# A change to a kernel

A Trainium2 kernel in raw Bass. Each change is traced through the code before it is run; then its result is given, and at the end why.

## The inputs

From the reference program:

~~~python
D_MODEL = 1024
BATCH = 1
SEQ = 256
DEPTH = 2
HEAD_DIM = 64
FOX_HEADS = 4
NSA_HEADS = 6
NSA_KV_HEADS = 2
DSA_HEADS = 6
MIX_WIDTH = (FOX_HEADS + NSA_HEADS + DSA_HEADS) * HEAD_DIM
ROPE_THETA = 10000.0
Q_BLOCK = 128
NSA_Q_BLOCK = 64
CMP_LEN = 32
CMP_STRIDE = 16
CMP_HIDDEN = 2 * HEAD_DIM
SEL_BLOCK = 64
SEL_TOPN = 16
WINDOW = 512
IDX_HEADS = 4
IDX_DIM = 64
DSA_TOPK = 256
N_EXPERTS = 64
N_GROUPS = 8
TOPK_GROUPS = 4
MOE_TOPK = 8
EXPERT_DIM = 256
SHARED_DIM = 256
ROUTED_SCALE = 2.5
MOE_BLOCK = 256
ALPHA = (2 * DEPTH) ** 0.25
BETA = (8 * DEPTH) ** -0.25
LN_EPS = 1e-5
NEG = -1e30
FORCE = 1e6
N_IN = sum(width for _, width in SEGMENTS)
kernel_name = 'hybrid_fox_nsa_dsa_moe_deepnorm'
_drawn_inputs = setup_inputs
def setup_inputs(seed: int = 0) -> dict:
    key = jax.random.key(seed)
    ks = jax.random.split(key, 24)
    def nrm(k, shape, scale):
        return jax.random.normal(k, shape, jnp.float32) * scale
    L = DEPTH
    return {
        'x': nrm(ks[0], (BATCH, SEQ, D_MODEL), 1.0),
        'w_in': nrm(ks[1], (L, D_MODEL, N_IN), D_MODEL ** -0.5),
        'fox_forget_bias': 3.0 + nrm(ks[2], (L, FOX_HEADS), 0.5),
        'cmp_pos_k': nrm(ks[3], (L, CMP_LEN, HEAD_DIM), 0.1),
        'cmp_w1_k': nrm(ks[4], (L, CMP_LEN * HEAD_DIM, CMP_HIDDEN), (CMP_LEN * HEAD_DIM) ** -0.5),
        'cmp_w2_k': nrm(ks[5], (L, CMP_HIDDEN, HEAD_DIM), CMP_HIDDEN ** -0.5),
        'cmp_pos_v': nrm(ks[6], (L, CMP_LEN, HEAD_DIM), 0.1),
        'cmp_w1_v': nrm(ks[7], (L, CMP_LEN * HEAD_DIM, CMP_HIDDEN), (CMP_LEN * HEAD_DIM) ** -0.5),
        'cmp_w2_v': nrm(ks[8], (L, CMP_HIDDEN, HEAD_DIM), CMP_HIDDEN ** -0.5),
        'w_out': nrm(ks[9], (L, MIX_WIDTH, D_MODEL), MIX_WIDTH ** -0.5 * BETA),
        'ln1_g': 1.0 + nrm(ks[10], (L, D_MODEL), 0.01),
        'ln1_b': nrm(ks[11], (L, D_MODEL), 0.01),
        'w_router': nrm(ks[12], (L, D_MODEL, N_EXPERTS), D_MODEL ** -0.5),
        'b_router': nrm(ks[13], (L, N_EXPERTS), 0.01),
        'w_gate': nrm(ks[14], (L, N_EXPERTS, D_MODEL, EXPERT_DIM), D_MODEL ** -0.5),
        'w_up': nrm(ks[15], (L, N_EXPERTS, D_MODEL, EXPERT_DIM), D_MODEL ** -0.5),
        'w_down': nrm(ks[16], (L, N_EXPERTS, EXPERT_DIM, D_MODEL), EXPERT_DIM ** -0.5 * BETA),
        'ws_gate': nrm(ks[17], (L, D_MODEL, SHARED_DIM), D_MODEL ** -0.5),
        'ws_up': nrm(ks[18], (L, D_MODEL, SHARED_DIM), D_MODEL ** -0.5),
        'ws_down': nrm(ks[19], (L, SHARED_DIM, D_MODEL), SHARED_DIM ** -0.5 * BETA),
        'ln2_g': 1.0 + nrm(ks[20], (L, D_MODEL), 0.01),
        'ln2_b': nrm(ks[21], (L, D_MODEL), 0.01),
    }
def setup_inputs(seed=0):
    import zlib
    import numpy as np
    out = dict(_drawn_inputs(seed))
    spreads = {}
    factors = {'cmp_pos_k': 4.265}
    for name, (base, spread) in spreads.items():
        noise = np.random.default_rng([zlib.crc32(name.encode()), seed]).standard_normal(out[name].shape)
        drawn = base * np.exp(spread * noise) if base else spread * noise
        out[name] = jnp.asarray(drawn.astype(out[name].dtype))
    for name, factor in factors.items():
        out[name] = (out[name] * factor).astype(out[name].dtype)
    return out
~~~

## The kernel

This version passes the check below. Parts that the changes do not touch are left out, as marked.

~~~python
import numpy as np
import concourse.bass as bass
from concourse import mybir
from contextlib import ExitStack
F32 = mybir.dt.float32
F32R = mybir.dt.float32r
BF16 = mybir.dt.bfloat16
I32 = mybir.dt.int32
ALU = mybir.AluOpType
ACT = mybir.ActivationFunctionType
AX = mybir.AxisListType.X
P = 128
DEPTH, D, T = 2, 1024, 256
TT = T // P
KD = D // P
HD = 64
FOX, NSA, GRP, DSA, IDX = 4, 6, 2, 6, 4
REP = NSA // GRP
SCALE = HD ** -0.5
PIECE = 256
N_IN_PIECES, N_OUT_PIECES = 11, 4
CROWS = 32
FROWS = 32
RING = 5
STREAM = [("in", c) for c in range(7)] + [("cmp", 0), ("cmp", 1)] + [("in", c) for c in range(7, 11)] + [("out", n) for n in range(4)]
SPLIT_IN = [n for n, (what, c) in enumerate(STREAM) if what == "in" and c >= 2]
SPLIT_OUT = [n for n, (what, c) in enumerate(STREAM) if what == "out"]
SPLIT = SPLIT_IN + SPLIT_OUT
# ... lines 29 to 35 stand in the diff
CPAIRS = CMP_LEN // 2
TOPK = min(256, T // 4)
NE, EF = 64, 256
NGRP = 8
MOE_TOPK = 8
TOPK_GROUPS = 4
PAIRS = NE // 2
SLOTS = 32
PAIR = 2 * SLOTS
SLOT_COLS = TT * 6 + 2
ROUNDS = P // SLOTS
SHARED_FROM, SHARED_TO = 13, 23
SHARED_AT = {**{SHARED_FROM + n: ("up", 2 + n // TT, n % TT) for n in range(4)},
             **{SHARED_FROM + 5 + n: ("down", n % 2, n // 2) for n in range(4)}}
UPS_DONE = {SHARED_FROM + n: n + 1 for n in range(4)}
EW = KD * 2 * EF + (EF // P) * D
EGU = KD * 2 * EF
QUARTERS, HALVES = 4, 2
CHUNKS = QUARTERS + HALVES
LOADS = CHUNKS // 2
ROOMS, LAST_ROOM = 8, 7
def room_of(k):
    return k % ROOMS if k < LOADS * PAIRS - 1 else 0
IN_TWO = [k for k in range(LOADS * PAIRS) if room_of(k) == LAST_ROOM or k in (0, 3, 8, 9, 10, 11, 12, 13, LOADS * PAIRS - 1)]
ROUTED_SCALE = 2.5
ALPHA = (2 * DEPTH) ** 0.25
LN_EPS = 1e-5
NEG = -1e30
TAKEN = -3.0e38
BIG = 3.0e38
ROPE_PIECES = (0, 1, 7, 8, 9, 10)
TURNED = (0, 1, 3, 7, 8, 9, 10)
COLUMN_MAJOR = (4, 5)
PLAIN = (2, 3, 4, 5, 6)
TILE_OF = {0: 0, 7: 8, 8: 10, 9: 14, 10: 12}
T_IQ, T_IK, T_DK, T_FQ, T_FK, T_NQ, T_KS, T_DQ, T_KW = 0, 2, 3, 4, 6, 8, 11, 12, 15
V_W, V_D, V_MISC, V_S, V_F = 0, 128, 192, 218, 346
VCOLS = 602
M_F, M_G, M_W = V_MISC, V_MISC + 4, V_MISC + 22
UNITS = ([("fox", 0, 0), ("fox", 1, 1)]
         + [(k, 2 + r, r) for r in range(REP) for k in ("slc", "win")]
         + [("dsa", 5 + i, i) for i in range(3)])
NU = len(UNITS)
TURNS = []
for _u, (_k, _o, _r) in enumerate(UNITS):
    TURNS.append(("unit", _u))
    if _k == "win":
        TURNS.append(("cmp", _r))
LATE = 7
SINGLE = 5
HEADS_BEFORE = {0: 3, 1: 7, 2: 9, 5: 10}
TURN_OF_UNIT = {u: v for v, (k, u) in enumerate(TURNS) if k == "unit"}
class Order:
    def __init__(self, eng, sem):
        self.eng, self.sem, self.n = eng, sem, 0
    def mark(self, ins):
        self.n += 1
        ins.then_inc(self.sem, 1)
    def link(self, ins):
        self.mark(ins)
        self.eng.wait_ge(self.sem, self.n)
    def settle(self):
        if self.n:
            self.eng.wait_ge(self.sem, self.n)
    def restart(self):
        self.settle()
        self.eng.sem_clear(self.sem)
        self.n = 0
def build(nc, x, x_t, first, pieces, rows, small, moe_w, ws, router, lnw, consts, out):
    ctx = ExitStack()
    with ctx:
        at = [(nc.sbuf_base + 63) // 64 * 64]
        def place(name, shape, dt=F32, where=None):
            size = int(np.prod(shape[1:])) * (2 if dt == BF16 else 4)
            size = (size + 31) // 32 * 32
            start = at[0] if where is None else where[0]
            t = nc.alloc_sbuf_tensor_at(name, shape, dt, offset=start)
            if where is None:
                at[0] += size
            else:
# ... lines 116 to 163 left out
        ln_s = place("ln_s", [P, TT, 24])
# ... lines 165 to 175 left out
        own_number = misc_c[:, TT * 16 + TT + P + 4:]
# ... lines 177 to 287 left out
        main, overs = Sweep("main_", PAIRS), [Sweep(f"over{l}_", 0) for l in range(DEPTH)]
# ... lines 289 to 291 left out
        hi_ready, lo_dve, lo_pool = sem("piece_hi_ready", len(SPLIT)), sem("piece_lo_by_vector", len(LO_VECTOR)), sem("piece_lo_by_gpsimd", len(LO_POOL))
# ... lines 293 to 308 left out
        def parts_ready(eng, n):
            if n in LO_VECTOR:
                eng.wait_ge(*at(lo_dve, LO_VECTOR.index(n) + 1))
# ... lines 312 to 358 left out
        with nc.Block() as block:
            @block.sync
            def _(sp):
# ... lines 362 to 478 left out
            def _(pe):
                for layer in range(DEPTH):
# ... lines 481 to 672 left out
                    def keep_clock(count):
                        for _ in range(count):
# ... lines 675 to 768 left out
                    def out_early(count):
                        for _ in range(count):
# ... lines 771 to 810 left out
                    def gates_on(count):
                        for _ in range(count):
# ... lines 813 to 969 left out
            def _(act):
                own = Order(act, act_own)
                for layer in range(DEPTH):
                    here[0] = layer
                    over = overs[layer]
                    def deviation(count, tiles, layers_back=0):
                        act.wait_ge(*at(ln_var, count, layers_back))
                        for t in tiles:
                            act.activation(ln_s[:, t, 19:20], ln_s[:, t, 15:16], ACT.Sqrt).then_inc(ln_rs, 1)
                    def read_plain(c):
                        for t in range(TT):
# ... lines 981 to 990 left out
                            elif c == 4:
                                act.activation(qkT[:, T_FQ + t, :], ps, ACT.Copy, scale=SCALE).then_inc(out_act, 1)
                            else:
                                act.copy(qkT[:, T_FK + t, :], ps).then_inc(out_act, 1)
                    def read_turned(c):
                        for t in range(TT):
# ... lines 997 to 1005 left out
                            elif c in TILE_OF:
                                n = TILE_OF[c]
                                src = b[:, 0:2 * P].rearrange("p (a c) -> p a c", a=2)
                                if c in (7, 10):
                                    own.mark(act.activation(qkT[:, n:n + 2, cols], src, ACT.Copy, scale=SCALE))
                                elif c in (8, 9):
                                    own.mark(act.activation(qkT[:, n, cols], src[:, 0], ACT.Copy, scale=SCALE))
# ... lines 1013 to 1015 left out
                            if c in (1, 3):
                                kv, o = (0, P) if c == 1 else (1, 0)
                                lo = 1 if t == 0 else 0
                                for g in range(GRP):
                                    own.mark(act.copy(cmpT[0:HD, kv, g, cols], b[halves[g], o:o + P]))
                                    own.mark(act.copy(cmpT[HD:P, kv, g, t * P + lo - 1:(t + 1) * P - 1], b[halves[g], o + lo:o + P]))
                            own.settle()
                            act.nop().then_inc(turned_out, 1)
                    def relu_dots(i):
                        act.wait_ge(*at(dots, i + 1))
                        if i == 1:
                            act.wait_ge(*at(dots_free, 2))
                        for h in range(2):
                            act.activation(rtmp[:, h, :], bank[6 + h][:, 0:3 * P], ACT.Relu).then_inc(dots_out, 1)
                    def misc():
                        own.settle()
                        act.wait_ge(*at(out_act, 2))
                        for t in range(TT):
                            act.activation(gates[:, t, :], vbuf[:, t, M_G:M_G + 18], ACT.Exp, scale=-1.0).then_inc(gate_exp, 1)
                        act.wait_ge(*at(fabs, 1))
                        own.link(act.activation(fz[:, 2, :], fz[:, 1, :], ACT.Exp, scale=-1.0))
                        act.activation(fz[:, 3, :], fz[:, 2, :], ACT.Ln, bias=1.0).then_inc(fln, 1)
                    def fox_rows_out():
                        act.wait_ge(*at(cum, 1))
                        act.wait_ge(*at(dots_free, 4))
                        if layer == 0:
                            act.wait_ge(once, 16 * 4)
                        for j in range(2):
                            act.activation(c_rows[:, j, :], bank[6][:, 0:T], ACT.Identity, scale=row_mix[:, 2 * j:2 * j + 1],
                                           bias=row_mix[:, 2 * j + 1:2 * j + 2]).then_inc(c_ready, 1)
                    def split_hi(n):
                        act.wait_ge(*at(piece_ld[n % RING], piece_count(n)))
                        hi_free(act, n)
                        act.copy(flat_piece(hi_of(n)), flat_piece(piece[n % RING])).then_inc(hi_ready, 1)
                    def split_last_hi(half):
                        n, cols = SPLIT_OUT[3], slice(half * SLOT // 8, (half + 1) * SLOT // 8)
                        act.wait_ge(*at(piece_ld[n % RING], piece_count(n)))
                        hi_free(act, n)
                        own.mark(act.copy(flat_piece(hi_of(n))[:, cols], flat_piece(piece[n % RING])[:, cols]))
                        if half:
                            own.settle()
                            act.nop().then_inc(hi_ready, 1)
                    if layer == 0:
                        for g in range(2):
                            first_half(act, 0, g)
                    else:
                        act.activation(ln_s[:, 0, 22:23], own_number[:, 0:1], ACT.Sqrt)
                        act.wait_ge(*at(main.dn, 2 * PAIRS, 1))
                        deviation(3, (0,), 1)
                        split_hi(2)
                        copy_xT(act, 4, 0, (bank[4], bank[5]), 1)
                        deviation(4, (1,), 1)
                        split_hi(3)
                        copy_xT(act, 4, 1, (bank[6], bank[7]), 1)
                    for g in range(2):
                        if layer == 0:
                            act.wait_ge(x_ld[g], 16)
                        else:
                            act.wait_ge(*at(xt_sb, 7 + g, 1))
                        act.copy(x_hi[:, 4 * g:4 * g + 4, :], xT[:, 4 * g:4 * g + 4, :]).then_inc(xhi_ready, 1)
                    if layer == 0:
                        split_hi(2)
                        split_hi(3)
                    read_turned(0)
                    split_hi(4)
                    if layer:
                        split_hi(5)
                    read_plain(2)
                    read_turned(1)
                    if not layer:
                        split_hi(5)
                    misc()
                    read_plain(3)
                    split_hi(6)
                    relu_dots(0)
                    read_plain(4)
                    relu_dots(1)
                    read_turned(3)
                    split_hi(9)
                    read_plain(5)
# ... lines 1096 to 1102 stand in the diff
                            act.wait_ge(*at(pt_ps, TURN_OF_UNIT[u - 2] + 1))
                        for h in range(2):
                            for q, (a, w) in enumerate(((0, P), (P, 2 * P))):
                                c = 2 * h + q
                                own.mark(act.activation(prob[:, u % 2, h, a:a + w], bank[score_bank(u) + h][:, a:a + w], ACT.Exp,
                                                        bias=sm_neg[:, u % 2, c:c + 1], accum_out=sm_sum[:, u % 2, c:c + 1]))
                        own.settle()
                        act.nop().then_inc(e_ready, 1)
                    def heads_out(v):
                        what, u = TURNS[v]
                        kind, o, _ = UNITS[u] if what == "unit" else ("cmp", 2 + u, 0)
                        if kind in ("fox", "dsa", "cmp"):
                            act.wait_ge(*at(pv, v + 1))
                            act.copy(xT[:, o, :], head_out(o)).then_inc(o_sb, 1)
                    def probs_out(v):
                        what, u = TURNS[v]
                        act.wait_ge(*at(pt_ps, v + 1))
                        if v >= 2:
                            act.wait_ge(*at(pv, v - 1))
                        if what == "unit":
                            own.mark(act.copy(probT[v % 2][:, :, :], banks[:, 4:6, 0:3 * P]))
                        else:
                            own.mark(act.copy(probT[v % 2][0:NC, :, :].rearrange("p h c -> p (h c)")[:, 0:2 * T], bank[4][0:NC, :]))
# ... lines 1126 to 1131 stand in the diff
                    act.activation(hgelu[:, 1, :], hgelu[:, 1, :], ACT.Exp, scale=1.0).then_inc(gelu_e, 1)
                    split_hi(SPLIT_OUT[0])
                    exps(1)
                    heads_out(0)
                    read_turned(7)
                    act.wait_ge(*at(hg_ps, 1))
                    act.copy(hgT[:, :], bank[7][:, P:P + 2 * CROWS]).then_inc(hg_sb, 1)
                    probs_out(1)
                    act.wait_ge(*at(kv_ps, 1))
                    act.copy(kcT[:, 0:NC], bank[6][:, 0:NC]).then_inc(kv_sb, 1)
                    act.copy(vc_sb[0:NC, :, :], bank[6][0:NC, 64:64 + P].rearrange("p (g c) -> p g c", g=GRP)).then_inc(kv_sb, 1)
                    split_hi(SPLIT_OUT[1])
                    heads_out(1)
                    read_turned(8)
                    exps(2)
                    read_turned(9)
                    act.wait_ge(*at(sc_sub, 1))
                    act.activation(pc[:, :, :, 0:NC], pc[:, :, :, 0:NC], ACT.Exp).then_inc(sc_exp, 1)
                    split_hi(SPLIT_OUT[2])
                    exps(3)
                    probs_out(2)
                    probs_out(3)
                    exps(4)
                    probs_out(4)
                    split_last_hi(0)
                    read_turned(10)
                    for v, (what, u) in list(enumerate(TURNS))[5:]:
                        if what == "unit" and u + 1 < NU:
                            exps(u + 1)
                        probs_out(v)
                        heads_out(v - 1)
                        if v == 7:
                            split_last_hi(1)
                    heads_out(len(TURNS) - 1)
                    halves = (slice(0, 512), slice(512, D))
                    def split_x(t, cols):
                        act.copy(xs[0][t][:, cols], x_sb[:, t, cols]).then_inc(split_a, 1)
                    def residual(t):
                        for c in range(2):
                            act.activation(bank[2 * t + c][:, :], x_sb[:, t, halves[c]], ACT.Copy, scale=ALPHA).then_inc(residual_in, 1)
                    def router_out(t):
                        act.wait_ge(*at(logits, t + 1))
                        act.activation(rt[:, 0, t, :], bank[5][:, t * NE:(t + 1) * NE], ACT.Sigmoid).then_inc(lg_exp, 1)
                    def split_again(t, cols, count):
                        act.wait_ge(*at(split_rest, count))
                        act.copy(xs[1][t][:, cols], rest[t][:, cols]).then_inc(split_b, 1)
                    def copy_x_half(g, from_):
                        act.wait_ge(*at(xt_ps, 2 + g + 1))
                        act.copy(xT[:, 4 * g:4 * g + 4, P:2 * P], from_.rearrange("p (k c) -> p k c", k=4)).then_inc(xt_sb, 1)
                    deviation(1, (0,))
                    normalised(act, 0, 0)
                    split_x(0, slice(0, D))
                    residual(0)
                    act.wait_ge(*at(mix, 2 * TT - 1))
                    split_again(0, slice(0, D), 1)
                    copy_xT(act, 0, 0, (bank[4], bank[6]))
                    deviation(2, (1,))
                    router_out(0)
                    act.wait_ge(*at(ln_half, 1))
                    split_x(1, halves[0])
                    copy_x_half(0, bank[4])
                    copy_x_half(1, bank[7])
                    normalised(act, 0, 1)
                    split_x(1, halves[1])
                    split_again(1, halves[0], 2)
                    router_out(1)
                    split_again(1, halves[1], 3)
                    residual(1)
                    act.wait_ge(*at(sh_ps, 1))
                    act.wait_ge(*at(split_c, 1))
                    act.activation(shS[:, :, :].rearrange("p f c -> p (f c)"), bank[6], ACT.Sigmoid).then_inc(sh_exp, 1)
                    A, B, C = bank[4], bank[5], bank[6]
                    def sigmoid(sw, k):
                        act.wait_ge(*at(sw.gu, QUARTERS * k))
                        act.activation(sig[:, :], C[:, 0:EF], ACT.Sigmoid).then_inc(sw.ex, 1)
                    def read_gathered(sw, par, k):
                        act.wait_ge(*at(sw.gat, 2 * k - 1))
                        act.copy(xgT[:, 0:4, :], A[:, :].rearrange("p (k c) -> p k c", k=4)).then_inc(sw.xg_act, 1)
                    def y_high(sw, par, k, last=False):
                        act.wait_ge(*at(sw.hotT, k))
                        for c in range(2):
                            act.wait_ge(*at(sw.dn, 2 * k + (c - 1)))
                            if last and c == 1:
                                act.activation(y_whole, B[:, :], ACT.Copy, scale=gslot[:, par:par + 1]).then_inc(sw.yh, 1)
                                continue
                            act.activation(y_hi[:, c * 512:(c + 1) * 512], (A, B)[c][:, :], ACT.Copy, scale=gslot[:, par:par + 1]).then_inc(sw.yh, 1)
                    def step(s, n, last=False, part=None):
# ... lines 1219 to 1221 left out
                        if part is not None and part[0] == "up":
                            _, f, t = part
# ... lines 1224 to 1250 left out
            def _(pool):
                own = Order(pool, pool_own)
                G = nc.gpsimd
                for layer in range(DEPTH):
# ... lines 1255 to 1261 left out
                    def split_lo(n):
                        pool.wait_ge(*at(hi_ready, SPLIT.index(n) + 1))
                        for k in range(KD):
                            own.mark(G.tensor_tensor(piece_lo[n % RING][:, k, :], piece[n % RING][:, k, :],
                                                     hi_of(n)[:, k, :].bitcast(F32), ALU.subtract))
                        own.settle()
                        pool.nop().then_inc(lo_pool, 1)
                    for n in LO_POOL:
                        if n == LO_POOL[-2]:
                            pool.wait_ge(*at(p_ready, 2))
                        split_lo(n)
# ... lines 1273 to 1278 left out
                    quarters = [slice(q * 256, (q + 1) * 256) for q in range(4)]
                    def x_rest(t, parts, count):
                        pool.wait_ge(*at(split_a, count))
                        for cols in parts:
                            own.mark(G.tensor_tensor(rest[t][:, cols], x_sb[:, t, cols], xs[0][t][:, cols], ALU.subtract))
                        own.settle()
                        pool.nop().then_inc(split_rest, 1)
                    def x_last(t, parts, count):
                        pool.wait_ge(*at(split_b, count))
                        for cols in parts:
                            own.mark(G.tensor_tensor(xs[2][t][:, cols], rest[t][:, cols], xs[1][t][:, cols], ALU.subtract))
                        own.settle()
                        pool.nop().then_inc(split_c, 1)
                    x_rest(1, quarters[0:2], 2)
                    x_rest(1, quarters[2:4], 3)
                    x_last(1, quarters[0:2], 2)
                    x_last(1, quarters[2:4], 3)
                    pool.wait_ge(*at(sh_gate, 1))
                    pool.wait_ge(*at(sh_up, 2 * TT))
                    G.tensor_tensor(shT[:, :, :], shS[:, :, :], shT[:, :, :], ALU.mult).then_inc(sh_h, 1)
            @block.vector
            def _(dve):
                own = Order(dve, dve_own)
                V = nc.vector
                for layer in range(DEPTH):
                    here[0] = layer
                    over = overs[layer]
                    def rotate(c, tiles=range(TT)):
                        for t in tiles:
                            j = 2 * TURNED.index(c) + t
                            slot = (2 * c + t) % 4
                            dve.wait_ge(*at(proj, 2 * c + t + 1))
                            if c >= 7:
                                prev = {7: 3, 8: 0, 9: 7, 10: 8}[c]
                                dve.wait_ge(*at(turned, 2 * TURNED.index(prev) + t + 1))
                            ps = ps_proj(c, t)
                            ph = ps.rearrange("p (h a c) -> p h a c", h=4, a=2)
                            cs = rope_cs[:, 0, t:t + 1, :].broadcast_to([P, 4, HD])
                            tm = rope_tmp[:, :].rearrange("p (h a c) -> p h a c", h=4, a=2)
                            own.mark(V.tensor_tensor(hq[:, slot, :].rearrange("p (h c) -> p h c", h=4), ps.rearrange("p (h c) -> p h c", h=4), cs, ALU.mult))
                            for a in range(2):
                                sn = rope_cs[:, 1, t:t + 1, a * 32:(a + 1) * 32].broadcast_to([P, 4, 32])
                                own.mark(V.tensor_tensor(tm[:, :, a, :], ph[:, :, 1 - a, :], sn, ALU.mult))
                            own.settle()
                            dve.nop().then_inc(out_dve, 1)
                            own.link(V.tensor_tensor(hq[:, slot, :], hq[:, slot, :], rope_tmp[:, :], ALU.add))
                            dve.nop().then_inc(hq_dve, 1)
                    def misc():
                        dve.wait_ge(*at(out_act, 2))
                        dve.wait_ge(*at(small_ld, 32))
                        for t in range(TT):
                            own.mark(V.tensor_tensor(fz[:, 0, t * 4:t * 4 + 4], vbuf[:, t, M_F:M_F + 4], biases[:, 0:FOX], ALU.add))
                            own.mark(V.tensor_scalar(w_idx[:, t, :], vbuf[:, t, M_W:M_W + 4], IDX ** -0.5, HD ** -0.5, ALU.mult, ALU.mult))
                        own.settle()
                        own.link(V.tensor_scalar(fz[:, 1, :], fz[:, 0, :], -1.0, None, ALU.mult))
                        V.tensor_tensor(fz[:, 1, :], fz[:, 1, :], fz[:, 0, :], ALU.max).then_inc(fabs, 1)
                        dve.wait_ge(*at(gate_exp, 2))
                        own.link(V.tensor_scalar(gates[:, :, :], gates[:, :, :], 1.0, None, ALU.add))
                        own.link(V.reciprocal(gates[:, :, :], gates[:, :, :]))
                        for t in range(TT):
                            own.mark(V.tensor_scalar(gates[:, t, 0:REP * GRP], gates[:, t, 0:REP * GRP], anyvis[:, t:t + 1], None, ALU.mult))
                        own.settle()
                        own.link(V.tensor_scalar(fz[:, 0, :], fz[:, 0, :], 0.0, None, ALU.min))
                        dve.wait_ge(*at(fln, 1))
                        V.tensor_tensor(fz[:, 3, :], fz[:, 0, :], fz[:, 3, :], ALU.subtract).then_inc(lf_ready, 1)
                    def index_sum(i):
                        for h in range(2):
                            n = 2 * i + h
                            dve.wait_ge(*at(dots_out, n + 1))
                            for t, (a, w) in enumerate(((0, P), (P, 2 * P))):
                                wt = w_idx[:, t, n:n + 1]
                                if n == 0:
                                    own.mark(V.tensor_scalar(score[:, a:a + w], rtmp[:, h, a:a + w], wt, None, ALU.mult))
                                else:
                                    own.mark(V.scalar_tensor_tensor(score[:, a:a + w], rtmp[:, h, a:a + w], wt, score[:, a:a + w], ALU.mult, ALU.add))
                            own.settle()
                            dve.nop().then_inc(dots_free, 1)
                    def index_top():
                        for a in (0, 2 * P):
                            own.mark(V.tensor_tensor(score[:, a:a + P], score[:, a:a + P], cmask[:, 0, :], ALU.add))
# ... lines 1359 to 1365 stand in the diff
                        own.link(V.tensor_scalar(score[:, :], score[:, :], -2.0e38, NEG, ALU.is_gt, ALU.mult))
                        for a in (0, 2 * P):
                            own.mark(V.tensor_tensor(score[:, a:a + P], score[:, a:a + P], cmask[:, 0, :], ALU.add))
                        own.settle()
                        V.tensor_copy(dmask[:, :], score[:, :]).then_inc(dmask_ready, 1)
                    def blocks(kv):
                        dve.wait_ge(*at(turned_out, 4 if kv == 0 else 6))
                        dve.wait_ge(*at(small_ld, 32))
                        pe_row = smalls[:, 2 * HD + kv * CPAIRS:2 * HD + (kv + 1) * CPAIRS]
                        half = CMP_STRIDE // 2
                        for a in range(CPAIRS // half):
                            i0, at_ = a * half, a * CMP_STRIDE
                            blk = blkT[:, kv, i0:i0 + half, 0:GRP * NC].rearrange("p i (g c) -> p i g c", g=GRP)
                            src = cmpT[:, kv, :, at_:at_ + CMP_STRIDE * NC].rearrange("p g (c i r) -> p i g c r", c=NC, r=2)[:, :, :, :, 0]
                            row = pe_row[:, i0:i0 + half].unsqueeze(2).unsqueeze(3).broadcast_to([P, half, GRP, NC])
                            own.mark(V.tensor_tensor(blk, src, row, ALU.add))
                        own.settle()
                        dve.nop().then_inc(blk_ready, 1)
                    def split_lo(n):
                        dve.wait_ge(*at(hi_ready, SPLIT.index(n) + 1))
                        V.tensor_tensor(flat_piece(piece_lo[n % RING]), flat_piece(piece[n % RING]),
                                        flat_piece(hi_of(n)).bitcast(F32), ALU.subtract).then_inc(lo_dve, 1)
                    for g in range(2):
                        dve.wait_ge(*at(xhi_ready, g + 1))
                        V.tensor_tensor(x_lo[:, 4 * g:4 * g + 4, :], xT[:, 4 * g:4 * g + 4, :], x_hi[:, 4 * g:4 * g + 4, :].bitcast(F32), ALU.subtract).then_inc(xlo_ready, 1)
                    if layer == 0:
                        dve.wait_ge(rope_ld, 16)
                    rotate(0)
                    split_lo(2)
                    split_lo(3)
                    rotate(1)
                    if layer == 0:
                        dve.wait_ge(once, 16 * 4)
                        own.mark(V.tensor_copy(identb[:, :], ident[:, :]))
                        for a in range(2):
                            own.mark(V.tensor_copy(cmask[:, a, :], cmask_f[:, :]))
# ... lines 1402 to 1408 stand in the diff
                    blocks(1)
                    def maxima(u):
                        dve.wait_ge(*at(s_ready, u + 1))
                        b = score_bank(u)
                        m = sm_neg[:, u % 2, :].rearrange("p (h q) -> p q h", h=2)
                        for q, (a, w) in enumerate(((0, P), (P, 2 * P))):
                            own.mark(V.tensor_reduce(m[:, q, :], banks[:, b:b + 2, a:a + w], AX, ALU.max, negate=True))
                        own.settle()
                        dve.nop().then_inc(m_ready, 1)
                    gv = gates[:, :, :].rearrange("p t (b g r) -> p b r g t", b=3, g=GRP)
                    def normalise(u):
                        kind, o, i = UNITS[u]
                        dve.wait_ge(*at(e_ready, u + 1))
                        r = sm_r[:, u % 2, :]
                        own.link(V.reciprocal(r, sm_sum[:, u % 2, :]))
                        if kind in ("slc", "win"):
                            rv = r.rearrange("p (h q) -> p h q", h=2)
                            own.link(V.tensor_tensor(rv, rv, gv[:, 1 if kind == "slc" else 2, i], ALU.mult))
                        rq = r.rearrange("p (h q) -> p q h", h=2)
                        for q, (a, w) in enumerate(((0, P), (P, 2 * P))):
                            pr = prob[:, u % 2, :, a:a + w]
                            own.mark(V.tensor_tensor(pr, pr, rq[:, q, :].unsqueeze(2).broadcast_to([P, 2, w]), ALU.mult))
# ... lines 1431 to 1437 stand in the diff
                    hx, hu, ho = (hgelu[:, j, :] for j in range(3))
                    own.link(V.tensor_copy(hx, bank[7][0:2 * CROWS, 0:P]))
                    own.link(V.tensor_tensor(hu, hx, hx, ALU.mult))
                    c1 = float(np.sqrt(2 / np.pi))
                    own.link(V.tensor_scalar(hu, hu, -2 * c1 * 0.044715, -2 * c1, ALU.mult, ALU.add))
                    own.link(V.tensor_tensor(hu, hu, hx, ALU.mult))
                    V.tensor_scalar(hu, hu, 80.0, None, ALU.min).then_inc(gelu_u, 1)
                    rotate(7, (1,))
                    maxima(1)
                    dve.wait_ge(*at(gelu_e, 1))
                    own.link(V.tensor_scalar(hu, hu, 1.0, None, ALU.add))
                    own.link(V.reciprocal(hu, hu))
                    V.tensor_tensor(ho, hx, hu, ALU.mult).then_inc(gelu_ready, 1)
                    normalise(1)
                    rotate(8)
                    index_mask()
                    split_lo(14)
                    rotate(9, (0,))
                    maxima(2)
                    rotate(9, (1,))
                    dve.wait_ge(*at(sc_ps, 1))
                    heads = REP * GRP
                    for t in range(TT):
                        for g in range(GRP):
                            ps = bank[6 + g][:, t * REP * 16:(t + 1) * REP * 16].rearrange("p (h c) -> p h c", h=REP)[:, :, 0:NC]
                            own.mark(V.tensor_tensor(pc[:, t, g:heads:GRP, 0:NC], ps, cvis[:, t:t + 1, 0:NC].broadcast_to([P, REP, NC]), ALU.add))
                    own.settle()
                    own.link(V.tensor_reduce(pcs[:, 0, :].rearrange("p (t h) -> p t h", t=TT), pc[:, :, :, 0:NC], AX, ALU.max))
                    for t in range(TT):
                        mx = pcs[:, 0, t * heads:(t + 1) * heads].unsqueeze(2).broadcast_to([P, heads, NC])
                        own.mark(V.tensor_tensor(pc[:, t, :, 0:NC], pc[:, t, :, 0:NC], mx, ALU.subtract))
                    own.settle()
                    dve.nop().then_inc(sc_sub, 1)
                    def cmp_norm():
                        dve.wait_ge(*at(sc_exp, 1))
                        own.link(V.tensor_reduce(pcs[:, 1, :].rearrange("p (t h) -> p t h", t=TT), pc[:, :, :, 0:NC], AX, ALU.add))
                        own.link(V.reciprocal(pcs[:, 2, :], pcs[:, 1, :]))
                        w = pcs[:, 2, :].rearrange("p (t r g) -> p t r g", t=TT, r=REP)
                        own.link(V.tensor_tensor(w, w, gates[:, :, 0:REP * GRP].rearrange("p t (g r) -> p t r g", g=GRP), ALU.mult))
                        rows_ = pc[:, :, :, 0:NC].rearrange("p t h c -> p (t h) c")
                        V.tensor_tensor(rows_, rows_, pcs[:, 2, :].unsqueeze(2).broadcast_to([P, TT * heads, NC]), ALU.mult).then_inc(pc_ready, 1)
                    def split_out(i, half):
                        n, cols = SPLIT_OUT[i], slice(half * SLOT // 8, (half + 1) * SLOT // 8)
                        dve.wait_ge(*at(hi_ready, SPLIT.index(n) + 1))
                        own.mark(V.tensor_tensor(flat_piece(piece_lo[n % RING])[:, cols], flat_piece(piece[n % RING])[:, cols],
                                                 flat_piece(hi_of(n)).bitcast(F32)[:, cols], ALU.subtract))
                    normalise(2)
                    maxima(3)
                    rotate(10, (0,))
                    normalise(3)
                    cmp_norm()
                    maxima(4)
                    rotate(10, (1,))
                    for u in range(4, NU):
                        normalise(u)
                        if 5 <= u < 9:
                            split_out(2 + (u - 5) // 2, (u - 5) % 2)
                        if u in (6, 8):
                            own.settle()
                            dve.nop().then_inc(lo_dve, 1)
                        if u == 4:
                            maxima(5)
                        if u + 2 < NU:
                            maxima(u + 2)
                    o = KD - 1
                    dve.wait_ge(*at(o_sb, KD))
                    dve.wait_ge(*at(heads_split, KD - 1))
                    own.link(V.tensor_copy(x_hi[:, o, :], xT[:, o, :]))
                    V.tensor_tensor(x_lo[:, o, :], xT[:, o, :], x_hi[:, o, :].bitcast(F32), ALU.subtract).then_inc(heads_split, 1)
                    def add_sublayer(t, c, sublayer):
                        xx = x_sb[:, t, c * 512:(c + 1) * 512]
                        own.link(V.scalar_tensor_tensor(xx, xx, ALPHA, sublayer, ALU.mult, ALU.add))
                        own.mark(V.bn_stats(ln_s[:, t, c * 6:c * 6 + 6], xx))
                    def centre(second, t, cols):
                        dve.wait_ge(*at(ln_ld, 16 * (second + 1)))
                        xx = x_sb[:, t, cols]
                        before = banks[:, 2 * t:2 * t + 2, :].rearrange("p b c -> p (b c)")[:, cols] if second else xx
                        own.mark(V.scalar_tensor_tensor(xx, before, ln_s[:, t, 12:13], lnp[:, 0, cols], ALU.subtract, ALU.mult))
                    def stretch(t, cols, done=ln_done):
                        own.settle()
                        xx = x_sb[:, t, cols]
                        V.scalar_tensor_tensor(xx, xx, ln_s[:, t, 18:19], lnp[:, 1, cols], ALU.mult, ALU.add).then_inc(done, 1)
                    whole, halves = slice(0, D), (slice(0, 512), slice(512, D))
                    def deviations(second, tiles, cols=whole):
                        own.settle()
                        for t in tiles:
                            own.mark(V.bn_aggr(ln_s[:, t, 12:14], ln_s[:, t, 0:12]))
                        own.settle()
                        v, y0, h, r, d = (ln_s[:, tiles[0]:tiles[-1] + 1, c] for c in range(15, 20))
                        V.tensor_scalar(v, ln_s[:, tiles[0]:tiles[-1] + 1, 13], LN_EPS, None, ALU.add).then_inc(ln_var, 1)
# ... lines 1528 to 1545 left out
                    for par in range(2):
                        own.mark(V.tensor_copy(gwp[par][:, TT * 6:SLOT_COLS], own_number))
# ... lines 1548 to 1676 left out
                    def statistics(c, t):
                        dve.wait_ge(*at(combined, c * TT + t + 1))
                        own.mark(V.bn_stats(ln_s[:, t, c * 6:c * 6 + 6], bank[2 * t + c]))
# ... lines 1680 to 1795 left out
~~~

## The check

Each version is built for the chip and then run in the instruction-level simulator with its race detector on. The run must end, and the outputs must be finite and agree with the reference within bounds. A version can fail by a data race, a semaphore race, a deadlock, NaN or inf, wrong values, a read of memory that it has not written, or a refusal by the build. The simulator fills memory that was never written with NaN and refuses most reads of bytes that still belong to an earlier tile. The race detector takes semaphore waits and drains, with what follows from them, as order. Queue order serves between TensorE's matmuls and transposes, except in the row-tile case below; on another engine it does not order a compute instruction's write after an earlier compute instruction's read, whatever the distance. It also counts as data races, when nothing orders them, two engines on one PSUM bank and 32-partition quadrant, reads included; two matmuls from different row tiles of one tiling mode into one bank and quadrant; and two Pool instructions in which different Q7 cores both read or both write the same 16 partitions, the cores being counted from each operand's start partition. A wait on an engine's compute instruction covers its earlier compute instructions. Most reads of SBUF or PSUM bytes last written under another tensor's name are refused, padding included.

## Change 1, to the kernel above

~~~diff
--- before.py
+++ after.py
@@ -29,7 +29,7 @@
 HI_RING = 4
 LAST_IN_SLOT = STREAM.index(("in", 10)) % RING
 assert LAST_IN_SLOT not in [n % RING for n in SPLIT_OUT]
-LO_VECTOR = (2, 3, 6, 14, 15, 16)
+LO_VECTOR = (2, 3, 14, 15, 16)
 LO_POOL = [n for n in SPLIT if n not in LO_VECTOR]
 CMP_LEN, CMP_STRIDE = 32, 16
 NC = (T - CMP_LEN) // CMP_STRIDE + 1
@@ -1096,7 +1096,7 @@
                     fox_rows_out()
                     split_hi(10)
                     read_plain(6)
-                    split_hi(11)
+                    act.activation(ln_s[:, 0, 22:23], own_number[:, 0:1], ACT.Exp)
                     def exps(u):
                         act.wait_ge(*at(m_ready, u + 1))
                         if u >= 2:
@@ -1126,6 +1126,7 @@
                         own.settle()
                         act.nop().then_inc(pt_sb, 1)
                     exps(0)
+                    split_hi(11)
                     split_hi(12)
                     probs_out(0)
                     act.wait_ge(*at(gelu_u, 1))
@@ -1359,7 +1360,9 @@
                         own.settle()
                         for a, w in ((0, P), (P, 2 * P)):
                             s = score[:, a:a + w]
-                            for _ in range(TOPK // 8):
+                            for i in range(TOPK // 8):
+                                if a and i == 5:
+                                    maxima(0)
                                 own.link(V.max(top8[:, :], s))
                                 own.link(V.match_replace(s, top8[:, :], s, TAKEN))
                     def index_mask():
@@ -1402,7 +1405,6 @@
                         own.settle()
                         dve.nop().then_inc(masks_ready, 1)
                     misc()
-                    split_lo(6)
                     index_sum(0)
                     index_sum(1)
                     blocks(0)
@@ -1431,7 +1433,6 @@
                         own.settle()
                         dve.nop().then_inc(p_ready, 1)
                     index_top()
-                    maxima(0)
                     rotate(7, (0,))
                     normalise(0)
                     dve.wait_ge(*at(hid, 1))
~~~

### Trace

1. The hunks in order.
- `LO_VECTOR` loses 6, so `LO_POOL` gains it. This touches `piece_lo[1]`, `lo_dve` and `lo_pool`.
- ACT: `split_hi(11)` leaves its place. A one-column Exp from `own_number[:, 0:1]` into `ln_s[:, 0, 22:23]` replaces it.
- ACT: `split_hi(11)` now follows `exps(0)`.
- DVE: `maxima(0)` runs inside `index_top`.
- DVE: `split_lo(6)` is removed.
- DVE: the old `maxima(0)` call is removed.

2. Split counts. `STREAM` gives in 0..6 at n=0..6, cmp at 7 and 8, in 7..10 at 9..12, and out at 13..16. `SPLIT` is 2,3,4,5,6,9,...,16. `LO_POOL` becomes 4,5,6,9,10,11,12,13, which is eight entries. The Pool loop covers each of them. `LO_POOL[-2]` is still 12, so the `p_ready` 2 wait stays before the same piece. `lo_dve` needs five marks: `split_lo(2)`, `split_lo(3)`, `split_lo(14)`, then the nops at u=6 (for 15) and u=8 (for 16). That makes five, and `parts_ready` uses `LO_VECTOR.index(n) + 1`. The counts close.

3. Piece 6 on Pool. It waits `hi_ready` 5; pieces 2,3,4,5,6 are the first five marks. It reads `piece[1]` and the high part, and writes `piece_lo[1]`, all in SBUF. Its next user, n=11, is also on Pool. That write waits `hi_ready` 8, behind the reload of `piece[1]`. The reload's wait is left out. Pool's `own.settle()` precedes the `lo_pool` mark, so PE sees the whole write.

4. Order of high splits. ACT now issues 6, 9, 10, then `exps(0)`, 11, 12, then 13. `hi_ready` marks stay in `SPLIT` order, so no count names a wrong piece. Can ACT deadlock? `exps(0)` waits `m_ready` 1, which needs `s_ready` 1 from PE. A cycle would need PE to project input 9 before unit 0's scores. `rotate(9)` comes after `normalise(1)` and `rotate(8)`, but PE's order is left out. No printed line forms the cycle.

5. The moved maxima. `TOPK` is min(256, 64)=64, so the loop has 8 trips. At a=0 the guard is false throughout. At a=128, i=0..4 do nothing extra, i=5 calls once, and i=6,7 continue. `maxima` is bound before `index_top()` is called, and its own `a, w` do not change the caller's `s`. Every `V.max` and `V.match_replace` is linked. DVE marks only its own semaphore between the new and old places, so the earlier wait on `s_ready` adds no cross-engine cycle.

6. Does the earlier `m_ready` uncover a race? `exps(0)` may now write `prob[:, 0]` and `sm_sum` while the last two trips update `score` and `top8`. `score` must live until `index_mask()`, already after `normalise(0)` and `normalise(1)`, so it cannot share bytes with both live probabilities. The placement of `top8` is left out. The scores' PSUM banks are read by DVE, and ACT reads after the settled `m_ready` nop, so those reads remain ordered.

7. The new Exp: operands. Both are SBUF, fp32, [128,1]. In layer 0, `fox_rows_out` has waited `once` 64 before it; whether `misc_c` is among those loads is left out. Column 22 is outside columns 15..19 used by the deviation code. The layer 1 Sqrt writes the same column, but many later `own` waits cover the earlier ACT write. No printed line reads the value.

8. The new Exp: its value. The existing preload takes Sqrt of this number, which is harmless for a nonnegative index. Exp has no scale or bias here. `own_number` is copied into the last two columns of `gwp`, with `SLOT_COLS = TT * 6 + 2`. That is two numbers per partition, which fits partition indices. If column 0 holds p, then p=88 gives about 1.65e38 and p=89 gives about 4.5e38, above the fp32 maximum of 3.4e38. Partitions 89..127 would therefore write inf. The kernel caps the other unbounded Exp input with `V.tensor_scalar(hu, hu, 80.0, None, ALU.min)`, and the softmax Exps subtract a maximum. The new line has no such bound. The Trainium skill does not say the result is clipped; its ScalarE page gives exp of +Inf as +Inf and mentions per-function saturation without fixing its value. The initialiser of `misc_c` is left out, so the index reading is inferred from the name and use.

9. Weighing. Counts, rings and the nested maxima close. PE's unseen order leaves a smaller deadlock risk. The most exposed access is the unbounded Exp of a partition number, which would yield inf on the way in both layers on every schedule, although the result is unused. The forecast is a non-finite value, with real doubt over the constant's contents and over whether a dead value is checked.

Verdict before the run: it produces NaN or inf (chance of passing: 42 in 100).

### Result

The version produced NaN or inf.

~~~text
NonfiniteError: dt.float32@misc_c_96_set+166:[[168, 128], [1, 1]]_acted has 40 nonfinite elements, 31.25%
~~~

## Trying a fix

Step 8 found this fault. The message's `misc_c` offset 166 is where `own_number` begins (32 + 2 + 128 + 4), read by the new Exp. Its 40 nonfinite elements of 128 likely mean numbers 1 to 128, since 89 to 128 overflow. The input needs an upper bound.

~~~diff
--- before.py
+++ after.py
@@ -1097,5 +1097,5 @@
                     split_hi(10)
                     read_plain(6)
-                    act.activation(ln_s[:, 0, 22:23], own_number[:, 0:1], ACT.Exp)
+                    act.activation(ln_s[:, 0, 22:23], own_number[:, 0:1], ACT.Exp, scale=-1.0)
                     def exps(u):
                         act.wait_ge(*at(m_ready, u + 1))
~~~

With `scale=-1.0` nonnegative numbers give results between 0 and 1, and the largest ones only shrink towards zero, so nothing overflows in either layer. The Exp keeps its place, operands and waits, and no count moves. What remains is what the stop may have hidden: PE's left-out order around the later `split_hi(11)`, and bytes of `top8` or `score` shared with the earlier `exps(0)`. Both look sound in the printed lines. Chance of passing: 82 in 100.

The patched version passed the check.

The run confirms that a bounded Exp argument clears the finding and that no second fault lay behind it in the simulator; the patched version was not run on a chip. It cures the overflow and changes only a value that no printed line reads: the Exp, the moved splits and the nested `maxima(0)` stay. The try calls both remaining doubts sound in the printed lines, but PE's order and the placement of `top8` are left out, so the run bears them out and the printed lines do not. The start of the column at 1 is inferred from the count of 40, since the initialiser is left out. No printed line needs the same mend.

## Why change 1 failed

The deciding rule is the checker's, taken from the message: an activation result must be finite even if no printed line uses it. Before the change no Exp of this number is printed; the printed preload takes `ACT.Sqrt`, finite for these values.

No run on the chip is shown. No printed line reads column 22 of `ln_s`, so likely only the checker objects. The ScalarE page describes saturation and special results as values, not as a fault.

The trace in hindsight. Step 8 decided it: an Exp of a per-partition number with no bound, set against the capped and maximum-subtracted Exps nearby. Its contents of the column were a guess from a left-out initialiser.

Step 8 is off in its count: "Partitions 89..127 would therefore write inf" gives 39 elements, one fewer than the run reported, so the column likely starts at 1, which puts the first overflow at partition 88. Its words "the other unbounded Exp input" also pass over the gates: `act.activation(gates[:, t, :], vbuf[:, t, M_G:M_G + 18], ACT.Exp, scale=-1.0)` has neither a cap nor a subtracted maximum.

Step 6 is off by one trip: the guard calls `maxima(0)` before the `V.max` of trip i=5, so the last three trips, 5, 6 and 7, may overlap `exps(0)`, not the last two.

The counts of steps 2 and 3 recompute: five `lo_dve` marks, eight `LO_POOL` entries, `hi_ready` 5 and 8. Steps 3, 4, 6 and 7 rested partly on left-out lines. The patched version keeps the moved splits and the nested `maxima(0)` and passes, so the deadlock doubt of step 4 and the race question of step 6 are settled in the simulator.

To carry over. When an activation is added whose result nobody reads, evaluate the function over the real operand on every partition: an Exp of an index up to about 128 overflows fp32, and this checker refuses a non-finite activation result in dead columns too.
